# A change to a kernel

A Trainium2 kernel in Tile for eight cores. Each change is traced through the code before it is run; then its result is given, and at the end why.

## The inputs

From the reference program:

~~~python
D_MODEL = 1024
BATCH = 1
SEQ = 2048
DEPTH = 1
N_MEM = 256
GLA_HEADS = 4
GLA_DK = D_MODEL // 16
GLA_DV = D_MODEL // 8
GLA_RANK = 16
GLA_GATE_NORM = 16.0
GLA_CHUNK = 64
SB_HEADS = 4
SB_DH = D_MODEL // 16
SB_BLOCK = 128
SB_GROUPS = 8
MEM_HEADS = 4
MEM_DH = D_MODEL // 16
GLA_QK_W = GLA_HEADS * GLA_DK
GLA_V_W = GLA_HEADS * GLA_DV
SB_W = SB_HEADS * SB_DH
MEM_W = MEM_HEADS * MEM_DH
D_MIX = GLA_V_W + SB_W + MEM_W
SPLIT_NAMES = ("gla_q", "gla_k", "gla_v", "gla_gate", "gla_alpha",
               "sb_q", "sb_k", "sb_v", "sb_gate", "mem_q", "mem_gate")
SPLIT_SIZES = (GLA_QK_W, GLA_QK_W, GLA_V_W, GLA_V_W, GLA_RANK,
               SB_W, SB_W, SB_W, SB_W, MEM_W, MEM_W)
D_IN = 3088
ALPHA = (2.0 * DEPTH) ** 0.25
BETA = (8.0 * DEPTH) ** -0.25
LN_EPS = 1e-5
RMS_EPS = 1e-6
kernel_name = "gla_stickbreaking_memxattn_deepnorm_hybrid"
_drawn_inputs = setup_float32
def setup_float32(seed: int = 0) -> dict:
    key = jax.random.key(0)
    ks = jax.random.split(key, 10)
    x = jax.random.normal(ks[0], (BATCH, SEQ, D_MODEL), jnp.float32)
    mem = jax.random.normal(ks[1], (BATCH, N_MEM, D_MODEL), jnp.float32)
    col_scale = np.full((D_IN,), D_MODEL ** -0.5, np.float32)
    off = 0
    for name, n in zip(SPLIT_NAMES, SPLIT_SIZES):
        if name in ("gla_v", "sb_v"):
            col_scale[off:off + n] *= BETA
        off += n
    w_in = jax.random.normal(ks[2], (DEPTH, D_MODEL, D_IN), jnp.float32) * jnp.asarray(col_scale)
    w_alpha2 = jax.random.normal(ks[3], (DEPTH, GLA_RANK, GLA_QK_W), jnp.float32) * GLA_RANK ** -0.5
    b_alpha = 0.1 * jax.random.normal(ks[4], (DEPTH, GLA_QK_W), jnp.float32)
    gla_norm_w = 1.0 + 0.02 * jax.random.normal(ks[5], (DEPTH, GLA_DV), jnp.float32)
    mkv_scale = np.concatenate([np.full((MEM_W,), D_MODEL ** -0.5, np.float32),
                                np.full((MEM_W,), D_MODEL ** -0.5 * BETA, np.float32)])
    w_mem_kv = jax.random.normal(ks[6], (DEPTH, D_MODEL, 2 * MEM_W), jnp.float32) * jnp.asarray(mkv_scale)
    w_out = jax.random.normal(ks[7], (DEPTH, D_MIX, D_MODEL), jnp.float32) * (D_MIX ** -0.5 * BETA)
    ln_g = 1.0 + 0.02 * jax.random.normal(ks[8], (DEPTH, D_MODEL), jnp.float32)
    ln_b = 0.02 * jax.random.normal(ks[9], (DEPTH, D_MODEL), jnp.float32)
    return {"x": x, "mem": mem, "w_in": w_in, "w_alpha2": w_alpha2, "b_alpha": b_alpha,
            "gla_norm_w": gla_norm_w, "w_mem_kv": w_mem_kv, "w_out": w_out,
            "ln_g": ln_g, "ln_b": ln_b}
def setup_float32(seed=0):
    import zlib
    import numpy as np
    out = dict(_drawn_inputs(seed))
    spreads = {}
    factors = {'mem': 6.657,
     'b_alpha': 6.255,
     'gla_norm_w': 43.02,
     'w_mem_kv': 5.744,
     'ln_g': 8.984,
     'ln_b': 8.555}
    for name, (base, spread) in spreads.items():
        noise = np.random.default_rng([zlib.crc32(name.encode()), seed]).standard_normal(out[name].shape)
        drawn = base * np.exp(spread * noise) if base else spread * noise
        out[name] = __import__('jax').numpy.asarray(drawn.astype(out[name].dtype))
    for name, factor in factors.items():
        out[name] = (out[name] * factor).astype(out[name].dtype)
    return out
def setup_inputs():
    return {k: jnp.asarray(v).astype(jnp.bfloat16) for k, v in setup_float32(0).items()}
~~~

## The kernel

This version passes the check below.

~~~python
import numpy as np
import ml_dtypes
import concourse.bass as bass
import concourse.tile as tile
from concourse import mybir
from concourse.libnrt import PhysicalAddress, get_dma_mask_from_physical, logical_to_physical_core_id
BF = mybir.dt.bfloat16
F32 = mybir.dt.float32
AF = mybir.ActivationFunctionType
OP = mybir.AluOpType
AX = mybir.AxisListType
GROUPS = [list(range(8))]
ALPHA = 2.0 ** 0.25
LN_EPS = 1e-5
RMS_EPS = 1e-6
NARM = 512
ECLAMP = 2.35e17
def input_shard_spec():
    return {}
def _tables():
    bf = ml_dtypes.bfloat16
    k = np.arange(128)[:, None]
    j = np.arange(128)[None, :]
    ident = (k == j).astype(np.float32)
    incl = (k >= j).astype(np.float32)
    comp = (k < j).astype(np.float32)
    rms = np.full((128, 128), 1.0 / 128.0, np.float32)
    tri64 = ((k % 64) <= np.arange(64)[None, :]).astype(np.float32)
    cb = np.concatenate([ident, incl, comp, rms, tri64], axis=1).astype(bf)
    tri = (k < j).astype(np.float32)
    one = np.ones((128, 128), np.float32)
    zero = np.zeros((128, 128), np.float32)
    pm = np.stack([np.concatenate([zero, tri], 1), np.concatenate([tri, one], 1)]).astype(bf)
    cf = np.zeros((2, 128, 8), np.float32)
    cf[:, :64, 0] = 1.0 / 16.0
    cf[:, 64:, 0] = -1.0 / 16.0
    cf[:, :64, 1] = np.log(0.125)
    cf[:, 64:, 2] = 1.0
    cf[1, :, 3] = 1.0
    cf[:, :, 4] = RMS_EPS
    cf[:, :, 5] = LN_EPS
    return cb, pm, cf
def kernel(tc, ins, outs):
    nc = tc.nc
    POOL = mybir.EngineType.Pool
    out = outs[0]
    cb_np, pm_np, cf_np = _tables()
    cb_d = nc.inline_tensor(cb_np, name="cb_tab")
    pm_d = nc.inline_tensor(pm_np, name="pm_tab")
    cf_d = nc.inline_tensor(cf_np, name="cf_tab")
    pid = nc.partition_id()
    par = pid % 2
    hd = pid // 2
    x3 = ins["x"].rearrange("o (b s r) c -> (o s) r b c", s=2, r=128)
    w_in = ins["w_in"][0].rearrange("(kt p) c -> p kt c", p=128)
    with (
        tc.sbuf_pool(name="c", bufs=1) as cp,
        tc.sbuf_pool(name="wk", bufs=1) as wp,
        tc.psum_pool(name="ps", bufs=4) as pp,
        tc.psum_pool(name="psz", bufs=1) as pz,
        tc.psum_pool(name="psr", bufs=1) as pr,
    ):
        nc.scalar.preload_act_table_set("natural_log_exp_and_others")
        cb = cp.tile([128, 576], BF, name="cb")
        cf = cp.tile([128, 8], F32, name="cf")
        pm = cp.tile([128, 2, 128], BF, name="pm")
        xr = cp.tile([128, 8, 1024], BF, name="xr", tag="big")
        wT1 = cp.tile([128, 8, 128], BF, name="wT1")
        wT2 = cp.tile([128, 8, 128], BF, name="wT2")
        wT3 = cp.tile([128, 8, 128], BF, name="wT3")
        wT4 = cp.tile([128, 8, 128], BF, name="wT4")
        wT5 = cp.tile([128, 8, 128], BF, name="wT5")
        wR = cp.tile([128, 8, 192], BF, name="wR")
        wkv = cp.tile([128, 8, 128], BF, name="wkv", tag="w0")
        memr = cp.tile([128, 2, 1024], BF, name="memr", tag="m0")
        wout = cp.tile([128, 8, 1024], BF, name="wout")
        wa2 = cp.tile([128, 128], BF, name="wa2")
        nwb = cp.tile([128, 1], BF, name="nwb")
        lngb = cp.tile([128, 2, 1024], BF, name="lngb")
        xres = [cp.tile([128, 1024], BF, name=f"xres{g}") for g in range(2)]
        zt = cp.tile([128, 512], BF, name="zt")
        nc.vector.memset(zt[:], 0.0)
        zero128 = zt[:, 0:128]
        warm = pp.tile([128, 512], F32, name="warm", tag="ps")
        for i in range(14):
            nc.tensor.matmul(warm[:], zero128, zt[:], start=True, stop=True)
        nc.vector.memset(wT5[:, :, 64:128], 0.0)
        nc.vector.memset(wa2[:], 0.0)
        rmask_t = cp.tile([128, 8, 64], F32, name="rmask")
        nc.vector.memset(rmask_t[:], 1.0)
        nc.vector.memset(rmask_t[:, :, 0:1], 0.0)
        def wl(eng, dst, base, n):
            eng.dma_start(out=dst, in_=w_in[:, :, bass.ds(base + hd * n, n)])
        def xl(i):
            nc.sync.dma_start(
                out=xr[:, 2 * i:2 * i + 2, :],
                in_=x3[bass.ds(par, 1), :, 2 * i:2 * i + 2, :].rearrange("s r b c -> (s r) b c"),
            )
        nc.scalar.dma_start(out=cb[:], in_=cb_d[:])
        xl(0)
        wl(nc.scalar, wT1[:, :, 0:64], 1552, 64)
        wl(nc.scalar, wT1[:, :, 64:128], 1808, 64)
        xl(1)
        wl(nc.scalar, wR[:, :, 0:64], 2064, 64)
        wl(nc.sync, wR[:, :, 64:192], 512, 128)
        xl(2)
        xl(3)
        wl(nc.sync, wT5[:, :, 0:64], 2576, 64)
        nc.sync.dma_start(out=wT5[:, :, 64:80], in_=w_in[:, :, 1536:1552])
        nc.gpsimd.dma_start(out=pm[:], in_=pm_d[bass.ds(par, 1), :, :].rearrange("s p (a c) -> (s p) a c", a=2))
        nc.gpsimd.dma_start(out=cf[:], in_=cf_d[bass.ds(par, 1), :, :].rearrange("s p c -> (s p) c"))
        for e in range(2):
            nc.gpsimd.dma_start(
                out=wa2[64:80, e * 64:e * 64 + 64], in_=ins["w_alpha2"][0][:, bass.ds(hd * 64, 64)]
            )
            nc.gpsimd.dma_start(
                out=wa2[96:97, e * 64:e * 64 + 64], in_=ins["b_alpha"][0:1, bass.ds(hd * 64, 64)]
            )
        nc.gpsimd.dma_start(out=nwb[:], in_=ins["gla_norm_w"][0].rearrange("(p o) -> p o", o=1))
        def loads_b():
            wl(nc.sync, wT4[:, :, 0:64], 2320, 64)
            wl(nc.sync, wT4[:, :, 64:128], 2832, 64)
            nc.sync.dma_start(out=memr[:], in_=ins["mem"][0].rearrange("(t p) c -> p t c", p=128))
            wkv_v = ins["w_mem_kv"][0].rearrange("(kt p) c -> p kt c", p=128)
            for e in range(2):
                nc.sync.dma_start(
                    out=wkv[:, :, e * 64:e * 64 + 64], in_=wkv_v[:, :, bass.ds(e * 256 + hd * 64, 64)]
                )
            wl(nc.sync, wT3[:], 1024, 128)
            wl(nc.sync, wT2[:, :, 0:64], 0, 64)
            wl(nc.sync, wT2[:, :, 64:128], 256, 64)
        def loads_c():
            wo = ins["w_out"][0]
            wouv = wout[:].rearrange("p (h t) c -> p h t c", t=2)
            nc.sync.dma_start(out=wouv[0:64, :, 1, :], in_=wo[512:768, :].rearrange("(h p) c -> p h c", p=64))
            nc.sync.dma_start(out=wouv[64:128, :, 1, :], in_=wo[768:1024, :].rearrange("(h p) c -> p h c", p=64))
            nc.sync.dma_start(out=wouv[:, :, 0, :], in_=wo[0:512, :].rearrange("(h p) c -> p h c", p=128))
            for g in range(2):
                xg = ins["x"][0][g * 1024:g * 1024 + 1024, :].rearrange("(a s j e) c -> s e a j c", a=4, s=2, j=16,
                                                                        e=8)
                for e in range(2):
                    nc.sync.dma_start(out=xres[g][e * 64:e * 64 + 64, :],
                                      in_=xg[e, bass.ds(pid, 1), :, :, :].rearrange("e a j c -> (e a) j c"))
            nc.sync.dma_start(out=lngb[:, 0, :], in_=ins["ln_g"][0:1, :].broadcast_to([128, 1024]))
            nc.sync.dma_start(out=lngb[:, 1, :], in_=ins["ln_b"][0:1, :].broadcast_to([128, 1024]))
        ident = cb[:, 0:128]
        incl = cb[:, 128:256]
        comp = cb[:, 256:384]
        rmsm = cb[:, 384:512]
        tri64 = cb[:, 512:576]
        sgn = cf[:, 0:1]
        lnq = cf[:, 1:2]
        indk = cf[:, 2:3]
        sv = cf[:, 3:4]
        reps = cf[:, 4:5]
        leps = cf[:, 5:6]
        rmask = rmask_t[:].rearrange("p a b -> p (a b)")
        xTt = cp.tile([128, 2, 8, 512], BF, name="xT", tag="bigT")
        xT = [xTt[:, i] for i in range(2)]
        qk = [cp.tile([128, 512], BF, name=f"qk{i}") for i in range(2)]
        vown = [cp.tile([128, 4, 128], BF, name=f"vown{i}") for i in range(2)]
        gv = [cp.tile([128, 4, 128], BF, name=f"gv{i}") for i in range(2)]
        kall = [cp.tile([128, 2, 512], BF, name=f"kall{i}") for i in range(2)]
        vall = [cp.tile([128, 2, 4, 128], BF, name=f"vall{i}") for i in range(2)]
        mqa = [cp.tile([128, 512], BF, name=f"mqa{i}") for i in range(2)]
        gg = [cp.tile([128, 512], BF, name=f"gg{i}") for i in range(2)]
        sg = [cp.tile([128, 512], BF, name=f"sg{i}") for i in range(2)]
        AT = [cp.tile([128, 4, 128], BF, name=f"AT{i}") for i in range(2)]
        kda = [cp.tile([128, 4, 128], BF, name=f"kda{i}") for i in range(2)]
        kdb = [cp.tile([128, 4, 128], BF, name=f"kdb{i}") for i in range(2)]
        ks = [cp.tile([128, 512], BF, name=f"ks{i}") for i in range(2)]
        qk1 = [cp.tile([128, 512], BF, name=f"qk1{i}") for i in range(2)]
        UDown = [cp.tile([64, 516], F32, name=f"UDown{i}") for i in range(2)]
        UDall = [cp.tile([64, 2, 516], F32, name=f"UDall{i}") for i in range(2)]
        Ua = [cp.tile([64, 4, 128], F32, name=f"Ua{i}") for i in range(2)]
        dch = [cp.tile([64, 4, 2], F32, name=f"dch{i}") for i in range(2)]
        Sp = [cp.tile([64, 5, 128], F32, name=f"Sp{i}") for i in range(2)]
        Sa = [cp.tile([128, 4, 128], BF, name=f"Sa{i}") for i in range(2)]
        Sb = [cp.tile([128, 4, 128], BF, name=f"Sb{i}") for i in range(2)]
        kmT = cp.tile([128, 256], BF, name="kmT")
        vm = cp.tile([128, 2, 128], BF, name="vm")
        memT = cp.tile([128, 8, 256], BF, name="memT", tag="m1")
        mix = [[cp.tile([128, 8, 64], BF, name=f"mix{i}_{t}") for t in range(2)] for i in range(2)]
        mrx = [[cp.tile([128, 512], BF, name=f"mrx{i}_{t}") for t in range(2)] for i in range(2)]
        fout = [cp.tile([128, 1024], BF, name=f"fout{i}") for i in range(2)]
        for i in range(2):
            eng = nc.vector if i == 0 else nc.gpsimd
            for t in (vown[i][:, :, 64:128], kall[i][64:128, :, :], AT[i][:], kda[i][:], kdb[i][:],
                      ks[i][64:128, :], Sa[i][64:128], Sb[i][64:128]):
                eng.memset(t, 0.0)
            nc.gpsimd.memset(mqa[i][96:128, :], 0.0)
            nc.gpsimd.memset(mqa[i][96:97, :], 1.0)
        nc.gpsimd.memset(kmT[64:128, :], 0.0)
        nc.gpsimd.memset(vm[:, :, 0:64], 0.0)
        nc.gpsimd.memset(Sp[0][:, 0, :], 0.0)
        def psb():
            return pp.tile([128, 512], F32, name="ps", tag="ps")
        def psb16(shape):
            return pp.tile(shape, BF, name="ps16", tag="ps")
        def target(arm, r):
            ph = logical_to_physical_core_id(arm.logical - arm.logical % 8 + r, arm.node_id_4)
            pa = PhysicalAddress.from_phys(ph, node_id=arm.node_id_4)
            return dict(pid=pa.pnc, routing_id=pa.rid, dma_engine_mask=get_dma_mask_from_physical(int(arm) % 128, ph))
        ecount = [0]
        def evac(out_ap, in_ap):
            ecount[0] += 1
            if ecount[0] % 2:
                nc.vector.tensor_copy(out_ap, in_ap)
            else:
                nc.scalar.copy(out_ap, in_ap)
        def x_transposes(hf):
            for b in range(4):
                ps = psb16([128, 8, 128])
                for kt in range(8):
                    nc.tensor.transpose(ps[:, kt, :], xr[:, hf * 4 + b, kt * 128:kt * 128 + 128], ident)
                evac(xT[hf][:, :, b * 128:b * 128 + 128], ps[:])
        def projT(w, hf):
            ps = psb()
            for kt in range(8):
                nc.tensor.matmul(ps[:], w[:, kt, :], xT[hf][:, kt, :], start=kt == 0, stop=kt == 7)
                if kt % 2 and kt < 7:
                    yield
            return ps
        def proj_qk(hf):
            ps = yield from projT(wT1, hf)
            nc.vector.tensor_copy(qk[hf][:], ps[:])
        def proj_v(hf):
            for b2 in range(2):
                ps = pp.tile([128, 2, 192], F32, name="psv", tag="ps")
                for b in range(2):
                    blk = b2 * 2 + b
                    for kt in range(8):
                        nc.tensor.matmul(ps[:, b, :], xT[hf][:, kt, blk * 128:blk * 128 + 128], wR[:, kt, :],
                                         start=kt == 0, stop=kt == 7)
                nc.vector.tensor_copy(vown[hf][:, b2 * 2:b2 * 2 + 2, 0:64], ps[:, :, 0:64])
                nc.scalar.copy(gv[hf][:, b2 * 2:b2 * 2 + 2, :], ps[:, :, 64:192])
        def pair_exchange(pairs, n):
            with tc.collective(replica_groups=GROUPS, shared_outs=[d[:] for d, _ in pairs], sems=1,
                               alternate_barrier_sems=True) as cc:
                (rv,) = cc.sems
                for arm in tc.SwitchCoreId([POOL], n=NARM):
                    r = arm.logical % 8
                    for dst in (r, r ^ 1):
                        t = target(arm, dst)
                        for dt, src in pairs:
                            np_ = src.shape[0]
                            d = dt[0:np_, r % 2]
                            cc.remote_dma(d, src, remote_sem=rv, **t)
                cc.wait_inc(rv, 16 * 2 * len(pairs), acquire=[d[:] for d, _ in pairs])
        def kv_exchange(hf):
            pair_exchange([(kall[hf], qk[hf][64:128, :]), (vall[hf], vown[hf][:])], 2)
        def proj_mqa(hf):
            ps = yield from projT(wT5, hf)
            nc.scalar.copy(mqa[hf][0:96, :], ps[0:96, :])
            yield
        def gate(w, hf, dst):
            ps = yield from projT(w, hf)
            t = wp.tile([128, 512], F32, name="gt")
            nc.scalar.activation(t[:], ps[:], AF.Exp, scale=-1.0)
            nc.vector.tensor_scalar_min(t[:], t[:], ECLAMP)
            nc.scalar.activation(t[:], t[:], AF.Ln, bias=1.0)
            nc.scalar.activation(t[:], t[:], AF.Exp, scale=-1.0)
            nc.vector.tensor_tensor(dst[hf][:], ps[:], t[:], op=OP.mult)
            yield
        def mixmul(hf, t, psl, src, gt):
            nc.vector.tensor_tensor(mix[hf][t][psl].rearrange("p S i -> p i S"),
                                    src[psl].rearrange("p (i S) -> p i S", S=8),
                                    gt[hf][psl].rearrange("p (i S) -> p i S", S=8), op=OP.mult)
        def mem_kv():
            for t in range(2):
                ps = psb16([128, 8, 128])
                for kt in range(8):
                    nc.tensor.transpose(ps[:, kt, :], memr[:, t, kt * 128:kt * 128 + 128], ident)
                evac(memT[:, :, t * 128:t * 128 + 128], ps[:])
                yield
            ps = pp.tile([128, 256], F32, name="pskm", tag="ps")
            for kt in range(8):
                nc.tensor.matmul(ps[:], wkv[:, kt, :], memT[:, kt, :], start=kt == 0, stop=kt == 7)
            nc.vector.tensor_copy(kmT[0:64, :], ps[0:64, :])
            yield
            ps = pp.tile([128, 2, 128], F32, name="psvm", tag="ps")
            for t in range(2):
                for kt in range(8):
                    nc.tensor.matmul(ps[:, t, :], memT[:, kt, t * 128:t * 128 + 128], wkv[:, kt, :],
                                     start=kt == 0, stop=kt == 7)
            nc.vector.tensor_copy(vm[:, :, 64:128], ps[:, :, 64:128])
            yield
        def mem_s(hf):
            pn = wp.tile([128, 4, 256], BF, name="pn")
            for b2 in range(2):
                ps = pp.tile([128, 2, 256], F32, name="pss", tag="ps")
                for b in range(2):
                    blk = b2 * 2 + b
                    nc.tensor.matmul(ps[:, b, :], mqa[hf][:, blk * 128:blk * 128 + 128], kmT[:], start=True, stop=True)
                mx = wp.tile([128, 2], F32, name="mx", bufs=2)
                nc.vector.tensor_reduce(mx[:], ps[:], axis=AX.X, op=OP.max)
                nmx = wp.tile([128, 2], F32, name="nmx", bufs=2)
                nc.vector.tensor_scalar_mul(nmx[:], mx[:], -0.125)
                sm = wp.tile([128, 2], F32, name="sm", bufs=2)
                pe = wp.tile([128, 2, 256], BF, name="pe")
                for b in range(2):
                    nc.scalar.activation(pe[:, b, :], ps[:, b, :], AF.Exp, bias=nmx[:, b:b + 1], scale=0.125,
                                         accum_out=sm[:, b:b + 1])
                rs = wp.tile([128, 2], F32, name="rs", bufs=2)
                nc.vector.reciprocal(rs[:], sm[:])
                for b in range(2):
                    nc.vector.tensor_scalar_mul(pn[:, b2 * 2 + b, :], pe[:, b, :], rs[:, b:b + 1])
            return pn
        def mem_t(hf, pn):
            pT = pp.tile([128, 2, 512], BF, name="pT", tag="ps")
            for b in range(4):
                for t in range(2):
                    nc.tensor.transpose(pT[:, t, b * 128:b * 128 + 128], pn[:, b, t * 128:t * 128 + 128], ident)
            pTs = wp.tile([128, 2, 512], BF, name="pTs")
            nc.vector.tensor_copy(pTs[:], pT[:])
            return pTs
        def mem_o(hf, pTs):
            for t in range(2):
                nc.tensor.matmul(oaccs[hf][:], vm[:, t, :], pTs[:, t, :], start=False, stop=False,
                                 skip_group_check=True)
        def gla_a(hf):
            pl = psb()
            nc.tensor.matmul(pl[:], wa2[:], mqa[hf][:], start=True, stop=True)
            ax = wp.tile([128, 512], F32, name="ax")
            nc.scalar.activation(ax[:], pl[:], AF.Abs)
            m0 = wp.tile([128, 512], F32, name="m0")
            nc.scalar.activation(ax[:], ax[:], AF.Exp, scale=-1.0)
            nc.scalar.activation(ax[:], ax[:], AF.Ln, bias=1.0)
            nc.vector.scalar_tensor_tensor(m0[:], pl[:], 0.0, ax[:], op0=OP.min, op1=OP.subtract)
            G = wp.tile([128, 8, 64], F32, name="G")
            Gf = G[:].rearrange("p a b -> p (a b)")
            nc.vector.tensor_tensor_scan(Gf, rmask, m0[:], 0.0, op0=OP.mult, op1=OP.add)
            Tk = wp.tile([128, 8, 1], F32, name="Tk", bufs=2)
            nc.vector.tensor_scalar_mul(Tk[:], G[:, :, 63:64], indk)
            D1 = wp.tile([128, 8, 64], F32, name="D1", bufs=2)
            nc.gpsimd.tensor_tensor(D1[:], G[:], Tk[:].broadcast_to([128, 8, 64]), op=OP.subtract)
            D2 = wp.tile([128, 8, 64], F32, name="D2", bufs=2)
            nc.gpsimd.tensor_tensor(D2[:], G[:], G[:, :, 31:32].broadcast_to([128, 8, 64]), op=OP.subtract)
            nc.vector.tensor_scalar(D2[:], D2[:], -640.0, 640.0, op0=OP.max, op1=OP.min)
            nc.scalar.activation(D1[:], D1[:], AF.Exp, scale=sgn, bias=lnq)
            nc.scalar.activation(D2[:], D2[:], AF.Exp, scale=sgn, bias=lnq)
            nc.scalar.activation(dch[hf][:].rearrange("p b t -> p (b t)"), G[0:64, :, 63], AF.Exp, scale=1.0 / 16.0)
            return D1, D2
        def gla_b(hf, D1, D2):
            ps = yield from projT(wT2, hf)
            E1 = D1[:].rearrange("p a b -> p (a b)")
            E2 = D2[:].rearrange("p a b -> p (a b)")
            nc.vector.tensor_tensor(qk1[hf][:], ps[:], E1, op=OP.mult)
            q2 = wp.tile([128, 512], BF, name="q2")
            nc.vector.tensor_tensor(q2[:], ps[:], E2, op=OP.mult)
            nc.scalar.copy(ks[hf][0:64, :], q2[64:128, :])
            return q2
        def gla_c(hf, q2):
            pA = pp.tile([128, 4, 128], F32, name="pA", tag="ps")
            for b in range(4):
                sl = slice(b * 128, b * 128 + 128)
                nc.tensor.matmul(pA[:, b, :], ks[hf][:, sl], q2[:, sl], start=True, stop=True)
            for e in range(2):
                pr_ = slice(e * 64, e * 64 + 64)
                nc.vector.tensor_tensor(
                    AT[hf][pr_, :, e * 64:e * 64 + 64], pA[pr_, :, e * 64:e * 64 + 64],
                    tri64[pr_, :].unsqueeze(1).broadcast_to([64, 4, 64]), op=OP.mult)
            pk = psb16([128, 4, 128])
            for b in range(4):
                nc.tensor.transpose(pk[:, b, :], qk1[hf][:, b * 128:b * 128 + 128], ident)
            nc.vector.tensor_copy(kda[hf][0:64, :, 0:64], pk[0:64, :, 64:128])
            nc.vector.tensor_copy(kdb[hf][64:128, :, 0:64], pk[64:128, :, 64:128])
        def gla_d(hf):
            pU = pp.tile([128, 4, 128], F32, name="pU", tag="ps")
            for b in range(4):
                nc.tensor.matmul(pU[:, b, :], kda[hf][:, b, :], gv[hf][:, b, :], start=True, stop=True)
            nc.scalar.copy(Ua[hf][:], pU[0:64])
            pV = pp.tile([128, 4, 128], F32, name="pV", tag="ps")
            for b in range(4):
                nc.tensor.matmul(pV[:, b, :], kdb[hf][:, b, :], gv[hf][:, b, :], start=True, stop=True)
            U = UDown[hf][:, 0:512].rearrange("p (b v) -> p b v", b=4)
            t = wp.tile([64, 4, 128], F32, name="ut")
            nc.gpsimd.tensor_tensor(t[:], Ua[hf][:], dch[hf][:, :, 1:2].broadcast_to([64, 4, 128]), op=OP.mult)
            nc.vector.tensor_tensor(U, t[:], pV[0:64], op=OP.add)
            nc.vector.tensor_tensor(UDown[hf][:, 512:516], dch[hf][:, :, 0], dch[hf][:, :, 1], op=OP.mult)
        def gla_state(hf):
            Ue = UDall[hf][:, 0, 0:512].rearrange("p (b v) -> p b v", b=4)
            Uo = UDall[hf][:, 1, 0:512].rearrange("p (b v) -> p b v", b=4)
            De = UDall[hf][:, 0, 512:516]
            Do = UDall[hf][:, 1, 512:516]
            Up = wp.tile([64, 4, 128], F32, name="Up")
            nc.gpsimd.tensor_tensor(Up[:], Ue, Do.unsqueeze(2).broadcast_to([64, 4, 128]), op=OP.mult)
            nc.gpsimd.tensor_tensor(Up[:], Up[:], Uo, op=OP.add)
            Dp = wp.tile([64, 4], F32, name="Dp", bufs=2)
            nc.gpsimd.tensor_tensor(Dp[:], De, Do, op=OP.mult)
            c1 = wp.tile([64, 4], F32, name="c1", bufs=2)
            nc.gpsimd.tensor_scalar(c1[:], De, 1.0, sv[0:64, :], op0=OP.subtract, op1=OP.mult)
            nc.gpsimd.tensor_scalar_add(c1[:], c1[:], 1.0)
            for p in range(4):
                last = Sp[1][:, 0, :] if (hf == 0 and p == 3) else Sp[hf][:, p + 1, :]
                nc.vector.scalar_tensor_tensor(last, Sp[hf][:, p, :], Dp[:, p:p + 1], Up[:, p, :],
                                               op0=OP.mult, op1=OP.add)
            t = wp.tile([64, 4, 128], F32, name="st")
            nc.gpsimd.tensor_tensor(t[:], Sp[hf][:, 0:4, :], c1[:].unsqueeze(2).broadcast_to([64, 4, 128]), op=OP.mult)
            so = wp.tile([64, 4, 128], F32, name="so")
            nc.vector.scalar_tensor_tensor(so[:], Ue, sv[0:64, :], t[:], op0=OP.mult, op1=OP.add)
            nc.gpsimd.tensor_copy(Sa[hf][0:64], so[:])
            t2 = wp.tile([64, 4, 128], F32, name="st2")
            nc.gpsimd.tensor_tensor(t2[:], so[:], dch[hf][:, :, 0:1].broadcast_to([64, 4, 128]), op=OP.mult)
            nc.gpsimd.tensor_tensor(Sb[hf][0:64], t2[:], Ua[hf][:], op=OP.add)
        def gla_out(hf):
            po = pp.tile([128, 512], F32, name="po", tag="ps")
            for b in range(4):
                sl = slice(b * 128, b * 128 + 128)
                m = nc.tensor.matmul(po[:, sl], gv[hf][:, b, :], AT[hf][:, b, :], start=True, stop=False,
                                     skip_group_check=True)
                if b == 0:
                    after_sb(m)
                for e, S in ((0, Sa), (1, Sb)):
                    s2 = slice(b * 128 + e * 64, b * 128 + e * 64 + 64)
                    nc.tensor.matmul(po[:, s2], S[hf][:, b, :], qk1[hf][:, s2], start=False, stop=e == 1,
                                     skip_group_check=True)
            sq = wp.tile([128, 512], BF, name="sq")
            nc.scalar.activation(sq[:], po[:], AF.Square)
            pq = psb()
            nc.tensor.matmul(pq[:], rmsm, sq[:], start=True, stop=True)
            rn = wp.tile([128, 512], F32, name="rn")
            nc.scalar.activation(rn[:], pq[:], AF.Ln, bias=reps)
            nc.scalar.activation(rn[:], rn[:], AF.Exp, scale=-0.5)
            on = wp.tile([128, 512], BF, name="on")
            nc.vector.scalar_tensor_tensor(on[:], po[:], nw32[:], rn[:], op0=OP.mult, op1=OP.mult)
            mixmul(hf, 0, slice(0, 128), on, gg)
        oaccs = []
        last = [None]
        def after_sb(inst):
            if last[0] is not None:
                tc.add_manual_dep(inst.ins, last[0].ins.name, mybir.DependencyInfo(
                    mybir.DependencyClass.Sync, mybir.DependencyReason.DATA), reason="order")
        def sb_all():
            seq = [(g, p) for g in range(2) for p in range(4 * g + 3, -1, -1)]
            def zstep(g, p):
                kh, kb = p // 4, p % 4
                c0 = max(0, p - 4 * g) * 128
                ksl = slice(kb * 128, kb * 128 + 128)
                z = pz.tile([128, 2, 512], F32, name="z", tag="z")
                for e in range(2):
                    nc.tensor.matmul(z[:, e, c0:512], kall[kh][:, 1 - e, ksl], qk[g][:, c0:512], start=True, stop=True)
                ee = wp.tile([128, 2, 512], BF, name="ee", bufs=3)
                nc.scalar.activation(ee[:, :, c0:512], z[:, :, c0:512], AF.Exp, scale=0.125)
                c1 = c0
                if p >= 4 * g:
                    c1 = c0 + 128
                    nc.vector.scalar_tensor_tensor(ee[:, :, c0:c1], ee[:, :, c0:c1], ECLAMP, pm[:],
                                                   op0=OP.min, op1=OP.mult)
                if c1 < 512:
                    nc.vector.tensor_scalar_min(ee[:, :, c1:512], ee[:, :, c1:512], ECLAMP)
                return ee
            def lnstep(g, p, ee):
                c0 = max(0, p - 4 * g) * 128
                sp = wp.tile([128, 2, 512], BF, name="sp", bufs=2)
                nc.scalar.activation(sp[:, :, c0:512], ee[:, :, c0:512], AF.Ln, bias=1.0)
                return sp
            ee = zstep(*seq[0])
            sp = lnstep(*seq[0], ee)
            yield
            for i, (g, p) in enumerate(seq):
                kh, kb = p // 4, p % 4
                c0 = max(0, p - 4 * g) * 128
                if p == 4 * g + 3:
                    run = pr.tile([128, 512], F32, name="run", tag="run")
                    nc.tensor.matmul(run[:], zero128, zt[:], start=True, stop=False, skip_group_check=True)
                    oacc = pr.tile([128, 512], F32, name="oacc", tag="oacc")
                    oaccs.append(oacc)
                    nc.tensor.matmul(oacc[:], zero128, zt[:], start=True, stop=False, skip_group_check=True)
                ww = wp.tile([128, 2, 512], BF, name="ww", bufs=2)
                def inc(e):
                    nc.tensor.matmul(run[:, c0:512], incl, sp[:, e, c0:512], start=False, stop=False,
                                     skip_group_check=True)
                    nc.scalar.activation(ww[:, e, c0:512], run[:, c0:512], AF.Exp, scale=-1.0)
                def cmp(e):
                    nc.tensor.matmul(run[:, c0:512], comp, sp[:, e, c0:512], start=False, stop=False,
                                     skip_group_check=True)
                def wmul(e):
                    nc.vector.tensor_tensor(ww[:, e, c0:512], ww[:, e, c0:512], ee[:, e, c0:512], op=OP.mult)
                def pv(e):
                    last[0] = nc.tensor.matmul(oacc[:, c0:512], vall[kh][:, 1 - e, kb, :], ww[:, e, c0:512], start=False,
                                     stop=(p == 0 and e == 1), skip_group_check=True)
                inc(0)
                if i + 1 < len(seq):
                    ee2 = zstep(*seq[i + 1])
                wmul(0)
                yield
                cmp(0)
                inc(1)
                if i + 1 < len(seq):
                    sp2 = lnstep(*seq[i + 1], ee2)
                wmul(1)
                yield
                if p > 0:
                    cmp(1)
                pv(0)
                pv(1)
                if p == 0:
                    mixmul(g, 1, slice(0, 128), oacc, sg)
                    yield "done"
                else:
                    yield
                if i + 1 < len(seq):
                    ee, sp = ee2, sp2
        def mix_a2a(g, t):
            with tc.collective(replica_groups=GROUPS, shared_outs=[mrx[g][t][:]], sems=1) as cc:
                (rv,) = cc.sems
                n = cc.remote_dma_broadcast_einops(mrx[g][t][:], mix[g][t][:], remote_sem=rv,
                                                   rearrange="R p S i -> S p (R i)")
                cc.wait_inc(rv, n, acquire=[mrx[g][t][:]])
        def out_proj_t(g, t, pss, last):
            if pss is None:
                pss = [psb(), psb()]
            for n in range(2):
                for h in range(4):
                    nc.tensor.matmul(pss[n][:], mrx[g][t][:, h * 128:h * 128 + 128], wout[:, h * 2 + t, n * 512:n * 512 + 512],
                                     start=(last == 0 and h == 0), stop=(last == 1 and h == 3), skip_group_check=True)
                    if h % 2:
                        yield
            return pss
        def out_ln(g, pss):
            y = cp.tile([128, 1024], F32, name=f"y{g}", tag=f"m{g}")
            st = wp.tile([128, 2, 6], F32, name="st6", bufs=2)
            for n in range(2):
                nsl = slice(n * 512, n * 512 + 512)
                nc.vector.scalar_tensor_tensor(y[:, nsl], xres[g][:, nsl], ALPHA, pss[n][:], op0=OP.mult, op1=OP.add)
                nc.vector.bn_stats(st[:, n, :], y[:, nsl])
            ag = wp.tile([128, 2], F32, name="ag", bufs=2)
            nc.vector.bn_aggr(ag[:], st[:].rearrange("p a b -> p (a b)"))
            rst = wp.tile([128, 1], F32, name="rst", bufs=2)
            nc.scalar.activation(rst[:], ag[:, 1:2], AF.Ln, bias=leps)
            nc.scalar.activation(rst[:], rst[:], AF.Exp, scale=-0.5)
            yn = cp.tile([128, 1024], BF, name=f"yn{g}", tag="w0")
            for n in range(2):
                nsl = slice(n * 512, n * 512 + 512)
                nc.vector.tensor_scalar(yn[:, nsl], y[:, nsl], ag[:, 0:1], rst[:], op0=OP.subtract, op1=OP.mult)
                nc.vector.tensor_tensor(yn[:, nsl], yn[:, nsl], lngb[:, 0, nsl], op=OP.mult)
                nc.vector.tensor_tensor(fout[g][:, nsl], yn[:, nsl], lngb[:, 1, nsl], op=OP.add)
        def gather_sends(cc, sems, fin, g):
            for arm in tc.SwitchCoreId([POOL], n=NARM):
                r = arm.logical % 8
                t = target(arm, 0)
                for q in range(4):
                    cc.remote_dma(fin[q * 32:q * 32 + 32, r, :], fout[g][q * 32:q * 32 + 32, :],
                                  remote_sem=sems[q], **t)
        def gather_waits(cc, sems, fin):
            for arm in tc.SwitchCoreId([POOL], n=NARM):
                if arm.logical % 8 == 0:
                    base = arm.logical - arm.logical % 8
                    for q in range(4):
                        n = 0
                        for r in range(8):
                            me = logical_to_physical_core_id(base + r, arm.node_id_4)
                            n += bin(get_dma_mask_from_physical(me, int(arm) % 128)).count("1")
                        cc.wait_inc(sems[q], n, acquire=[fin[q * 32:q * 32 + 32]])
        def out_write(g, fin):
            ov = out[0][g * 1024:g * 1024 + 1024, :].rearrange("(a s j e) c -> s a j (e c)", a=4, s=2, j=16)
            for q in range(4):
                eng = nc.sync if q % 2 == 0 else nc.scalar
                eng.dma_start(out=ov[q // 2, 2 * (q % 2):2 * (q % 2) + 2],
                              in_=fin[q * 32:q * 32 + 32].rearrange("p r c -> p (r c)"))
        def run_all(gen):
            for _ in gen:
                pass
        nw32 = cp.tile([128, 1], F32, name="nw32")
        def fill():
            DA = gla_a(0)
            yield from gate(wT4, 0, sg)
            yield from mem_kv()
            DB = gla_a(1)
            q2 = yield from gla_b(0, *DA)
            pn0 = mem_s(0)
            yield
            yield from gate(wT3, 0, gg)
            gla_c(0, q2)
            gla_d(0)
            pair_exchange([(UDall[0], UDown[0][:])], 1)
            yield
            pTs = mem_t(0, pn0)
            yield
            q2 = yield from gla_b(1, *DB)
            mem_o(0, pTs)
            yield
            pn1 = mem_s(1)
            yield
            yield from gate(wT4, 1, sg)
            gla_c(1, q2)
            gla_d(1)
            pair_exchange([(UDall[1], UDown[1][:])], 1)
            yield
            nc.vector.tensor_copy(nw32[:], nwb[:])
            gla_state(0)
            mix_a2a(0, 1)
            gla_out(0)
            mix_a2a(0, 0)
            yield
            pTs = mem_t(1, pn1)
            yield
            mem_o(1, pTs)
            yield
            yield from gate(wT3, 1, gg)
            gla_state(1)
            gla_out(1)
            pss0 = [psb(), psb()]
            yield from out_proj_t(0, 1, pss0, 0)
            yield from out_proj_t(0, 0, pss0, 1)
            out_ln(0, pss0)
            yield
        with tc.manual_schedule(engines={mybir.EngineType.PE, mybir.EngineType.Pool, mybir.EngineType.SP}):
            x_transposes(0)
            run_all(proj_qk(0))
            proj_v(0)
            kv_exchange(0)
            nc.vector.tensor_copy(wT4[0:1, 0, 0:1], vown[0][0:1, 3, 0:1])
            loads_b()
            x_transposes(1)
            run_all(proj_mqa(0))
            run_all(proj_qk(1))
            proj_v(1)
            run_all(proj_mqa(1))
            kv_exchange(1)
            nc.vector.tensor_copy(wout[0:1, 1, 0:1], kall[1][0:1, 0, 0:1])
            loads_c()
        fin0 = cp.tile([128, 8, 1024], BF, name="fin0", tag="big")
        for q in range(8):
            nc.vector.memset(fin0[:, q, :], 0.0)
        F = fill()
        for _ in sb_all():
            for _ in range(2):
                next(F, None)
        run_all(F)
        fin1 = cp.tile([128, 8, 1024], BF, name="fin1", tag="bigT")
        for q in range(8):
            nc.vector.memset(fin1[:, q, :], 0.0)
        with tc.collective(replica_groups=GROUPS, shared_outs=[mrx[1][0][:], mrx[1][1][:], fin0[:]], sems=6) as cc:
            for t in range(2):
                if t == 1:
                    gather_sends(cc, cc.sems[2:], fin0, 0)
                n = cc.remote_dma_broadcast_einops(mrx[1][t][:], mix[1][t][:], remote_sem=cc.sems[t],
                                                   rearrange="R p S i -> S p (R i)")
                cc.wait_inc(cc.sems[t], n, acquire=[mrx[1][t][:]])
            gather_waits(cc, cc.sems[2:], fin0)
        out_write(0, fin0)
        pss1 = [psb(), psb()]
        run_all(out_proj_t(1, 0, pss1, 0))
        run_all(out_proj_t(1, 1, pss1, 1))
        out_ln(1, pss1)
        with tc.collective(replica_groups=GROUPS, shared_outs=[fin1[:]], sems=4, alternate_barrier_sems=True) as cc:
            gather_sends(cc, cc.sems, fin1, 1)
            gather_waits(cc, cc.sems, fin1)
        out_write(1, fin1)
~~~

## The check

Each version is built for the chip and then run in the instruction-level simulator with its race detector on. The run must end, and the outputs must be finite and agree with the reference within bounds. A version can fail by a data race, a semaphore race, a deadlock, NaN or inf, wrong values, a read of memory that it has not written, or a refusal by the build. The simulator fills memory that was never written with NaN and refuses most reads of bytes that still belong to an earlier tile. Tile gives a tile its slot at its first write; tiles of one tag take their slots in the order in which the code first writes them, while other ready work may be reordered; a deadlock over slots is found when the kernel is built.

## Change 1, to the kernel above

~~~diff
--- before.py
+++ after.py
@@ -118,6 +118,8 @@
             )
         nc.gpsimd.dma_start(out=nwb[:], in_=ins["gla_norm_w"][0].rearrange("(p o) -> p o", o=1))
         def loads_b():
+            wl(nc.sync, wT2[:, :, 0:64], 0, 64)
+            wl(nc.sync, wT2[:, :, 64:128], 256, 64)
             wl(nc.sync, wT4[:, :, 0:64], 2320, 64)
             wl(nc.sync, wT4[:, :, 64:128], 2832, 64)
             nc.sync.dma_start(out=memr[:], in_=ins["mem"][0].rearrange("(t p) c -> p t c", p=128))
@@ -127,8 +129,6 @@
                     out=wkv[:, :, e * 64:e * 64 + 64], in_=wkv_v[:, :, bass.ds(e * 256 + hd * 64, 64)]
                 )
             wl(nc.sync, wT3[:], 1024, 128)
-            wl(nc.sync, wT2[:, :, 0:64], 0, 64)
-            wl(nc.sync, wT2[:, :, 64:128], 256, 64)
         def loads_c():
             wo = ins["w_out"][0]
             wouv = wout[:].rearrange("p (h t) c -> p h t c", t=2)
@@ -559,59 +559,50 @@
                 eng = nc.sync if q % 2 == 0 else nc.scalar
                 eng.dma_start(out=ov[q // 2, 2 * (q % 2):2 * (q % 2) + 2],
                               in_=fin[q * 32:q * 32 + 32].rearrange("p r c -> p (r c)"))
+        def drain(gen):
+            while True:
+                try:
+                    next(gen)
+                except StopIteration as e:
+                    return e.value
         def run_all(gen):
             for _ in gen:
                 pass
         nw32 = cp.tile([128, 1], F32, name="nw32")
         def fill():
-            DA = gla_a(0)
             yield from gate(wT4, 0, sg)
             yield from mem_kv()
-            DB = gla_a(1)
-            q2 = yield from gla_b(0, *DA)
             pn0 = mem_s(0)
             yield
             yield from gate(wT3, 0, gg)
-            gla_c(0, q2)
-            gla_d(0)
-            pair_exchange([(UDall[0], UDown[0][:])], 1)
-            yield
             pTs = mem_t(0, pn0)
             yield
-            q2 = yield from gla_b(1, *DB)
             mem_o(0, pTs)
             yield
             pn1 = mem_s(1)
             yield
-            yield from gate(wT4, 1, sg)
-            gla_c(1, q2)
-            gla_d(1)
-            pair_exchange([(UDall[1], UDown[1][:])], 1)
-            yield
-            nc.vector.tensor_copy(nw32[:], nwb[:])
-            gla_state(0)
-            mix_a2a(0, 1)
             gla_out(0)
             mix_a2a(0, 0)
             yield
+            yield from gate(wT4, 1, sg)
+            mix_a2a(0, 1)
             pTs = mem_t(1, pn1)
             yield
+            pss0 = [psb(), psb()]
+            yield from out_proj_t(0, 0, pss0, 0)
+            yield from out_proj_t(0, 1, pss0, 1)
+            out_ln(0, pss0)
             mem_o(1, pTs)
             yield
             yield from gate(wT3, 1, gg)
-            gla_state(1)
             gla_out(1)
-            pss0 = [psb(), psb()]
-            yield from out_proj_t(0, 1, pss0, 0)
-            yield from out_proj_t(0, 0, pss0, 1)
-            out_ln(0, pss0)
             yield
         with tc.manual_schedule(engines={mybir.EngineType.PE, mybir.EngineType.Pool, mybir.EngineType.SP}):
             x_transposes(0)
             run_all(proj_qk(0))
             proj_v(0)
             kv_exchange(0)
-            nc.vector.tensor_copy(wT4[0:1, 0, 0:1], vown[0][0:1, 3, 0:1])
+            nc.vector.tensor_copy(wT2[0:1, 0, 0:1], vown[0][0:1, 3, 0:1])
             loads_b()
             x_transposes(1)
             run_all(proj_mqa(0))
@@ -624,14 +615,20 @@
         fin0 = cp.tile([128, 8, 1024], BF, name="fin0", tag="big")
         for q in range(8):
             nc.vector.memset(fin0[:, q, :], 0.0)
+        nc.vector.tensor_copy(nw32[:], nwb[:])
+        for hf in range(2):
+            q2 = drain(gla_b(hf, *gla_a(hf)))
+            gla_c(hf, q2)
+            gla_d(hf)
+            pair_exchange([(UDall[hf], UDown[hf][:])], 1)
+        gla_state(0)
+        gla_state(1)
         F = fill()
         for _ in sb_all():
             for _ in range(2):
                 next(F, None)
         run_all(F)
         fin1 = cp.tile([128, 8, 1024], BF, name="fin1", tag="bigT")
-        for q in range(8):
-            nc.vector.memset(fin1[:, q, :], 0.0)
         with tc.collective(replica_groups=GROUPS, shared_outs=[mrx[1][0][:], mrx[1][1][:], fin0[:]], sems=6) as cc:
             for t in range(2):
                 if t == 1:
@@ -643,9 +640,35 @@
         out_write(0, fin0)
         pss1 = [psb(), psb()]
         run_all(out_proj_t(1, 0, pss1, 0))
+        warm = pz.tile([128, 2, 512], F32, name="warm2", tag="z")
+        for i in range(10):
+            m = nc.tensor.matmul(warm[:, 0, :], zero128, zt[:], start=True, stop=True)
+            if i == 0:
+                after_sb(m)
         run_all(out_proj_t(1, 1, pss1, 1))
         out_ln(1, pss1)
         with tc.collective(replica_groups=GROUPS, shared_outs=[fin1[:]], sems=4, alternate_barrier_sems=True) as cc:
-            gather_sends(cc, cc.sems, fin1, 1)
-            gather_waits(cc, cc.sems, fin1)
+            for arm in tc.SwitchCoreId([POOL], n=NARM):
+                r = arm.logical % 8
+                for q in range(4):
+                    psl = slice(q * 32, q * 32 + 32)
+                    if r == 0:
+                        cc.remote_dma(fin1[psl, 0, :], fout[1][psl, :], remote_sem=cc.sems[q], **target(arm, 0))
+                    else:
+                        cc.remote_dma(fin1[psl, r, :], fout[1][psl, :], remote_sem=cc.sems[q], **target(arm, 0))
+                if r != 0:
+                    base = arm.logical - r
+                    t = target(arm, r)
+                    full = t["dma_engine_mask"]
+                    for q in range(4):
+                        psl = slice(q * 32, q * 32 + 32)
+                        for k in range(8):
+                            half = get_dma_mask_from_physical(
+                                logical_to_physical_core_id(base + k, arm.node_id_4),
+                                logical_to_physical_core_id(base, arm.node_id_4))
+                            m = full if bin(half).count("1") == 16 else 0x00FF
+                            cc.remote_dma(fin1[psl, k, :], fout[1][psl, :], remote_sem=cc.sems[q],
+                                          pid=t["pid"], routing_id=t["routing_id"], dma_engine_mask=m)
+            for q in range(4):
+                cc.wait_inc(cc.sems[q], 96, acquire=[fin1[q * 32:q * 32 + 32]])
         out_write(1, fin1)
~~~

### Trace

1. The hunks, in order.
 - `loads_b`: the two `wT2` loads move to the front of the SP queue's group; same bytes, same columns.
 - `drain(gen)`: new helper, returns a generator's return value.
 - `fill()`: all `gla_a/b/c/d`, `pair_exchange` and `gla_state` calls leave it; `gla_out(0)`, `mix_a2a(0, 0)`, `gate(wT4, 1, sg)`, `mix_a2a(0, 1)`, the output projection and `out_ln(0)` get a new order. Touches `mix[0][0]`, `mix[0][1]`, `mrx[0][*]`, `oaccs`, PSUM tag `ps`.
 - The tiny ordering copy now writes `wT2[0:1, 0, 0:1]`, not `wT4`.
 - A straight GLA block before `F = fill()`: `nw32`, both halves' a to d, both exchanges, both states.
 - The `fin1` memsets go.
 - Ten warm matmuls into `warm2`, tag `z`.
 - Last gather: dummy sends on cores r != 0, and a constant wait of 96 on each of four semaphores.

2. `wT2` order. The copy writes one element of `wT2`, then `wl(nc.sync, wT2[:, :, 0:64], 0, 64)` overwrites it, and the other load fills 64:128. All 128 columns are written before `projT(wT2, hf)`. `wT4` loses its stub write, but its two loads cover 0:64 and 64:128. Nothing is left unwritten here.

3. Early GLA block. Does every operand have an earlier writer?
 - `gla_a` reads `wa2` and `mqa[hf]`; both `proj_mqa` calls ran in the manual schedule, and rows 96:128 were memset.
 - `gla_b` returns `q2`; through `drain`, `StopIteration.value` delivers it. Inside, `yield from projT` passes `ps`.
 - `gla_c` reads `ks`, `qk1`, `tri64`, `ident`; `gla_d` reads `gv`, written by `proj_v`.
 - `gla_state(0)` writes `Sp[0][:, 1..3]` and `Sp[1][:, 0]`; `gla_state(1)` reads the latter. `Sp[0][:, 0]` has its memset.
 - `nw32` is copied before any `gla_out`.
 
 Work tiles such as `q2`, `G`, `Ua` see half 0 finished before half 1 in code order. This block closes on those writers.

4. How the fill interleaves. The driver takes two `next(F, None)` after each `sb_all` yield, so after sb yield k, nexts 2k-1 and 2k run.
 - `sb_all`: one yield after the prologue, then three per `seq` entry. `seq` has 4 entries for g=0 (p = 3, 2, 1, 0), then 8 for g=1.
 - i=0: yields 2, 3, 4. i=1: 5, 6, 7. i=2: 8, 9, 10. i=3: 11, 12, 13. i=4: 14, 15, 16.
 - `mixmul(g, 1, slice(0, 128), oacc, sg)` for g=0 is traced at i=3, after `pv(1)`, between yields 12 and 13. By yield 12's turn, nexts up to 24 have run.
 - `oaccs[1]` is appended after yield 13, so it exists from next 27.

 Therefore `mem_o(0)` must be in nexts up to 24 and anything reading `mix[0][1]` must be in next 25 or later.

5. Yields of the new fill, counted. `projT` yields at kt = 1, 3, 5, so 3; `gate` adds one, so 4. `mem_kv` yields twice in its loop, once after `kmT`, once after `vm`, so 4.
 - `gate(wT4, 0, sg)`: 1 to 4.
 - `mem_kv()`: 5 to 8.
 - `mem_s(0)`, yield: 9.
 - `gate(wT3, 0, gg)`: 10 to 13.
 - `mem_t(0, pn0)`, yield: 14.
 - `mem_o(0, pTs)`, yield: 15. This runs after sb yield 8, with `oaccs[0]` present and before its `mixmul`. Good.
 - `mem_s(1)`, yield: 16.
 - `gla_out(0)`, `mix_a2a(0, 0)`, yield: 17.
 - `gate(wT4, 1, sg)`: 18 to 21.
 - `mix_a2a(0, 1)`, `mem_t(1, pn1)`, yield: 22.

 So `mix_a2a(0, 1)` is issued in next 22, after sb yield 11.

6. Question: is `mix[0][1]` written by then? Its writers: only `mixmul(0, 1, ...)` inside `sb_all`; `gla_out` writes `mix[hf][0]`. The tile list `mix = [[cp.tile(...)...` has no memset. At sb yield 11 the generator has only done `inc(0)` and the next `zstep` of i=3, that is g=0, p=0; `pv(0)`, `pv(1)` and `mixmul` come after yield 12. The send
 `n = cc.remote_dma_broadcast_einops(mrx[g][t][:], mix[g][t][:], ...)`
 therefore stands in program order ahead of the only write of its source. Tile derives its dependencies from the access history in that order, so it can make the later `mixmul` wait for the send, not the reverse. The send reads a tile never written, without a slot from a first write.

7. Check of the count against the earlier fill, to rule out an arithmetic slip. There: gate 4, mem_kv 8, `gla_b(0)` 11, yield 12, gate 16, yield 17 after `pair_exchange`, `mem_t` 18, `gla_b(1)` 21, `mem_o(0)` 22, `mem_s(1)` 23, gate 27, yield 28, then `mix_a2a(0, 1)` in next 29. Next 29 falls after sb yield 15, past the `mixmul` before yield 13, and `mem_o(0)` in next 22 is still ahead of it. Both constraints hold under this counting. Removing seven yields from ahead of the exchange brought 29 to 22, three nexts short of 25.

8. The other side of the same order. `gla_out(0)` in next 17 calls `after_sb` with `last[0]` set by i=1's `pv(1)`; that instruction exists already, so the dependency points backwards. `out_proj_t` yields four per call, 23 to 30, and `mem_o(1, pTs)` falls in next 31, after sb yield 16; `oaccs[1]` exists, so there is no index error. `out_proj_t(0, 1, ...)` would consume the unwritten data.

9. The tail. `warm2` takes tag `z` after the last `z`, writes its own bank only. The dummy sends write `fin1` rows k = 0..7 on each core r != 0, covering all the bytes `out_write` reads there, in place of the memset; core 0 gets all eight rows from the real senders. The dummies use 16 bits or `0x00FF`, 8 bits, following the mask sizes towards core 0. A sum of 96 fits four senders of 16 and four of 8; the routing function's masks are not printed, so that constant stays unconfirmed. It comes later than step 6.

10. Forecast. The certain fault is the read in step 6: fixed by the trace order, present on every schedule, and earlier than anything in the tail. The simulator's NaN fill could also surface as NaN downstream, but the origin is a read of memory that was never written, which is expected to be reported first. The version is expected to fail by that read.

Verdict before the run: it reads memory that it has not written, or goes out of bounds (chance of passing: 4 in 100).

### Result

The version read memory that it had not written, or went out of bounds.

~~~text
concourse.bass_interp.WorkerFailure: Worker process crashed during simulation: 1 (exit code 1), 4 (exit code 1), 5 (exit code 1), 8 (exit code 1)
Worker 1 raised RuntimeError: Attempt to read data for sbuf tensor mix0_1_220 (id: 71) accessed memory that's uninitialized
(The other workers' errors are in this exception's `raised`, and on stderr.)
~~~

## Trying a fix

Step 6 found this: `mix0_1_220` is `mix[0][1]`, read by `mix_a2a(0, 1)` in next 22, while its `mixmul` precedes sb yield 13. The exchange needs next 25 or later, and before `out_proj_t(0, 1, ...)`; directly before that call is next 27.

~~~diff
--- before.py
+++ after.py
@@ -586,9 +586,9 @@
             yield
             yield from gate(wT4, 1, sg)
-            mix_a2a(0, 1)
             pTs = mem_t(1, pn1)
             yield
             pss0 = [psb(), psb()]
             yield from out_proj_t(0, 0, pss0, 0)
+            mix_a2a(0, 1)
             yield from out_proj_t(0, 1, pss0, 1)
             out_ln(0, pss0)
~~~

`out_proj_t(0, 0, ...)` yields in nexts 23 to 26, so the exchange moves to next 27, after sb yield 14 and behind the `mixmul`. Both `pss0` tiles hold two of four `ps` slots across it, with no new `ps` tile until `out_ln(0)`, so no slot cycle appears. No yield count changes; `mem_o(1, pTs)` stays in next 31. The remaining risk is the tail, where the constant 96 rests on unprinted mask sizes. Chance of passing: 82 in 100.

The patched version passed the check.

The pass confirms that the send in next 27 follows the `mixmul`, and that nothing behind it fails this check, the constant 96 included; the patched version was not run on a chip. The patch cures the fault and gives up only the earlier place of `mix_a2a(0, 1)`. The order still rests on a count of yields: the driver loop, which ignores `yield "done"`, is the other place to mend.

## Why change 1 failed

The deciding rule comes from the code and the Tile model: dependencies follow the order in which instructions are traced, so a write traced later can only wait for the read. In the first kernel the same call sat in next 29, after yield 15; only the number of yields protected it. On a chip (not run) the send would push whatever SBUF held, and `out_proj_t(0, 1, ...)` would multiply it into the output.

The trace in hindsight. The forecast was right. Steps 4 to 6 decided it.

False words:
- Step 3, "Work tiles such as `q2`, `G`, `Ua`": `Ua` is one `cp` tile per half.
- Step 6, "has only done `inc(0)` and the next `zstep`": `wmul(0)` also precedes yield 11.
- Step 7, "Removing seven yields": eight left (3 + 1 + 3 + 1) and the one after `gla_out(0)` moved ahead, net seven.

None changes the verdict. Step 9 rested on masks not printed; the patched version keeps that tail, the 96 and the dropped `fin1` memsets, so the pass clears them for the simulator.

To carry over. When generators are interleaved by a fixed number of `next` calls and steps are moved within one or out of it, recount which call issues each read and compare it with the yield after which the other generator writes that tile. Tying the read to an event of the writer removes the count.
